# A change to a kernel

A Trainium2 kernel in raw Bass. Each change is traced through the code before it is run; then its result is given, and at the end why.

## The inputs

From the reference program:

~~~python
D_MODEL = 2048
BATCH = 1
SEQ = 256
DEPTH = 2
RET_HEAD_DIM = 256
RET_HEADS = (D_MODEL // 2) // RET_HEAD_DIM
RET_WIDTH = RET_HEADS * RET_HEAD_DIM
RET_CHUNK = 128
POOL_WINDOWS = (2, 4, 8, 16)
POOL_WIDTH = D_MODEL - RET_WIDTH
POOL_GROUP = POOL_WIDTH // len(POOL_WINDOWS)
EVEN_IN = 4 * RET_WIDTH + POOL_WIDTH
ATTN_HEAD_DIM = 64
ATTN_Q_HEADS = D_MODEL // ATTN_HEAD_DIM
ATTN_KV_HEADS = ATTN_Q_HEADS // 8
ATTN_GROUP = ATTN_Q_HEADS // ATTN_KV_HEADS
ATTN_Q_WIDTH = ATTN_Q_HEADS * ATTN_HEAD_DIM
ATTN_KV_WIDTH = ATTN_KV_HEADS * ATTN_HEAD_DIM
ODD_IN = ATTN_Q_WIDTH + 2 * ATTN_KV_WIDTH
WINDOW = 128
ATTN_BLOCK = 128
D_FF = 5632
CONV_WIDTH = 3
N_EVEN = (DEPTH + 1) // 2
N_ODD = DEPTH // 2
DEEPNORM_ALPHA = (2 * DEPTH) ** 0.25
DEEPNORM_BETA = (8 * DEPTH) ** -0.25
LN_EPS = 1e-5
kernel_name = 'hybrid_retention_pool_swa_sink_convffn'
_drawn_inputs = setup_inputs
def setup_inputs(seed: int = 0) -> dict:
    key = jax.random.key(seed)
    ks = jax.random.split(key, 16)
    def nrm(k, shape, scale):
        return jax.random.normal(k, shape, jnp.float32) * scale
    return {
        'x': nrm(ks[0], (BATCH, SEQ, D_MODEL), 1.0),
        'ln_gain': 1.0 + nrm(ks[1], (DEPTH, 2, D_MODEL), 0.02),
        'ln_bias': nrm(ks[2], (DEPTH, 2, D_MODEL), 0.02),
        'even_w_in': nrm(ks[3], (N_EVEN, D_MODEL, EVEN_IN), D_MODEL ** -0.5),
        'pool_w': nrm(ks[4], (N_EVEN, len(POOL_WINDOWS), POOL_GROUP, POOL_GROUP), POOL_GROUP ** -0.5),
        'pool_scale': 1.0 + nrm(ks[5], (N_EVEN, POOL_WIDTH), 0.1),
        'even_w_out': nrm(ks[6], (N_EVEN, D_MODEL, D_MODEL), DEEPNORM_BETA * D_MODEL ** -0.5),
        'attn_w_qkv': nrm(ks[7], (N_ODD, D_MODEL, ODD_IN), D_MODEL ** -0.5),
        'attn_b_qkv': nrm(ks[8], (N_ODD, ODD_IN), 0.02),
        'attn_sinks': nrm(ks[9], (N_ODD, ATTN_Q_HEADS), 0.5),
        'attn_w_out': nrm(ks[10], (N_ODD, ATTN_Q_WIDTH, D_MODEL), DEEPNORM_BETA * ATTN_Q_WIDTH ** -0.5),
        'ffn_w_in': nrm(ks[11], (DEPTH, D_MODEL, 2 * D_FF), D_MODEL ** -0.5),
        'ffn_conv_w': nrm(ks[12], (DEPTH, CONV_WIDTH, 2 * D_FF), CONV_WIDTH ** -0.5),
        'ffn_conv_b': nrm(ks[13], (DEPTH, 2 * D_FF), 0.02),
        'ffn_w_out': nrm(ks[14], (DEPTH, D_FF, D_MODEL), DEEPNORM_BETA * D_FF ** -0.5),
    }
def setup_inputs(seed=0):
    import zlib
    import numpy as np
    out = dict(_drawn_inputs(seed))
    spreads = {}
    factors = {'attn_b_qkv': 8.0, 'attn_sinks': 5.103, 'ffn_conv_b': 6.075}
    for name, (base, spread) in spreads.items():
        noise = np.random.default_rng([zlib.crc32(name.encode()), seed]).standard_normal(out[name].shape)
        drawn = base * np.exp(spread * noise) if base else spread * noise
        out[name] = jnp.asarray(drawn.astype(out[name].dtype))
    for name, factor in factors.items():
        out[name] = (out[name] * factor).astype(out[name].dtype)
    return out
~~~

## The kernel

This version passes the check below. Parts that the changes do not touch are left out, as marked.

~~~python
from contextlib import ExitStack
import numpy as np
import concourse.bass as bass
from concourse import mybir
F32 = mybir.dt.float32
F32R = mybir.dt.float32r
ALU = mybir.AluOpType
ACT = mybir.ActivationFunctionType
AX_X = mybir.AxisListType.X
P = 128
SEQ, D = 256, 2048
TOK = SEQ // P
KT = D // P
COLS = 512
GK = 4
KG = KT // GK
NCH = D // COLS
D_FF = 5632
FC = D_FF // COLS
FT = 2 * D_FF // P
TPC = COLS // P
CONV = 3
ALPHA = 4 ** 0.25
EPS = 1e-5
RH, RD = 4, 256
RW = RH * RD
WINDOWS = (2, 4, 8, 16)
AH, AD, KVH = 32, 64, 4
PAIRS = AH // 2
MASKED = -1e37
RAW, SPLIT, LEAD = 4, 3, 2
EVEN_COLS = [0, 512, 1024, 1536, 2048, 2560, 4096, 4608, 3072, 3584]
EVEN_OUT_KG = [2, 3, 0, 1]
ODD_COLS = [2048, 0, 512, 1024, 1536]
ODD_OUT_ORDER = [(0, 0), (0, 1), (1, 0), (1, 1), (0, 2), (1, 2), (0, 3), (1, 3)] + \
                [(n, kg) for n in (2, 3) for kg in range(KG)]
S_EVEN_IN = 0
S_EVEN_OUT = S_EVEN_IN + len(EVEN_COLS) * KG
S_FFN0 = S_EVEN_OUT + NCH * KG
FFN_GROUPS = 3 * KG * FC
S_ODD_IN = S_FFN0 + FFN_GROUPS
S_ODD_OUT = S_ODD_IN + len(ODD_COLS) * KG
S_FFN1 = S_ODD_OUT + NCH * KG
S_END = S_FFN1 + FFN_GROUPS
S_FFN = [S_FFN0, S_FFN1]
S_OUT = [S_EVEN_OUT, S_ODD_OUT]
FILL_X, FILL_RET, FILL_LN0, FILL_LN1, FILL_ATT, FILL_LN2 = 0, 8, 12, 20, 28, 36
FILL_LN = [FILL_LN0, FILL_LN1, FILL_LN2]
ATT_FILL_BANKS = [2, 3, 2, 3, 4, 5, 4, 5]
def fill_bank(n):
    if FILL_ATT <= n < FILL_LN2:
        return ATT_FILL_BANKS[n - FILL_ATT]
    return 4 + n % 4
TP_EVEN = 0
TP_FFN0 = TP_EVEN + 8
TP_ODD = TP_FFN0 + 4 * FC
TP_FFN1 = TP_ODD + 1 + KT // 2
TP_FFN = [TP_FFN0, TP_FFN1]
RET_AT = 24
POOL_AT = 32
ATT_AT = S_ODD_IN + 2 * KG
BURSTS = PAIRS + 2
LOOP_OWN = 12
class Count:
    def __init__(self):
        self.n, self.turn, self.per, self.start = 0, None, 0, 0
    def now(self):
        return self.n if self.turn is None else self.n + self.turn * self.per
    def enter(self, turn, per):
        self.turn, self.per, self.start = turn, per, self.n
    def leave(self, turns):
        assert self.n - self.start == self.per, (self.n - self.start, self.per)
        self.n, self.turn = self.start + self.per * turns, None
def build_trunk(nc, x, ln_gain, ln_bias, even_w_in, pool_w, pool_scale, even_w_out, attn_w_qkv, attn_b_qkv,
# ... lines 75 to 83 left out
    with ExitStack() as ctx:
        sb = lambda name, shape, dt=F32: ctx.enter_context(nc.sbuf_tensor(name, shape, dt))
        sem = lambda name: ctx.enter_context(nc.semaphore(name))
        xres = sb("xres", [P, TOK, D])
        T = sb("T", [P, KT, 2 * SEQ], F32R)
        raw = sb("raw", [P, RAW, GK, COLS])
        w_hi = sb("w_hi", [P, SPLIT, GK, COLS], F32R)
        w_lo = sb("w_lo", [P, SPLIT, GK, COLS], F32R)
        gT = sb("gT", [P, TPC, 2 * SEQ], F32R)
        ident = sb("ident", [P, P])
        prow = sb("prow", [FT, 8, P])
        prow2 = sb("prow2", [18, 2, P])
        taps = sb("taps", [P, 8, FT])
        qk_bias = sb("qk_bias", [P, 18])
        p_scale = sb("p_scale", [P, 8])
        stats = sb("stats", [P, TOK, NCH, 6])
        mean_var = sb("mean_var", [P, TOK, 2])
        rstd = sb("rstd", [P, TOK])
        arena = sb("arena", [P, 15232])
        used_words = [0]
        def take(*shape):
            n = int(np.prod(shape))
            a = arena[:, used_words[0]:used_words[0] + n]
            used_words[0] += n
            assert used_words[0] <= 15232, used_words[0]
            names = "abcd"[:len(shape)]
            if len(shape) > 1:
                a = a.rearrange(f"p ({' '.join(names)}) -> p {' '.join(names)}",
                                **{c: s for c, s in zip(names, shape)})
            return a
        qT = take(8, SEQ)
        kT = take(8, SEQ)
        v_nat = take(TOK, RW)
        u_nat = take(TOK, RW)
        y_nat = take(TOK, RW)
        probs = take(2, 3 * P)
        dec = take(RH, 3 * P)
        tapsw = take(4, 3 * P)
        pw = sb("pw", [P, 4, 2, 256])
        pooledT = qT
        poolT = kT
        silu_g = v_nat
# ... lines 126 to 128 left out
        used_words[0] = 0
# ... lines 130 to 133 left out
        S = take(2, 3 * P)
        PT = take(2, 3 * P)
# ... lines 136 to 140 left out
        used_words[0] = 0
# ... lines 142 to 148 left out
        ps = ctx.enter_context(nc.psum_tensor("ps", [P, 8, COLS], F32))
# ... lines 150 to 157 left out
        hi_ready = sem("hi_ready")
        lo_ready = sem("lo_ready")
        used = sem("used")
# ... lines 161 to 203 left out
        def _(sp):
            def load(s, source, turn=0):
                if not isinstance(turn, int) or s >= RAW:
                    sp.wait_ge(lo_ready, s - RAW + 1 + turn * 12)
                sp.dma_start(raw[:, s % RAW], source).then_inc(raw_landed[s % RAW], 16)
            def load_params(m):
                l, which = divmod(m, 2)
                sp.dma_start(lnp[:, 0], ln_gain[l, which:which + 1, :].to_broadcast([P, D])) \
                    .then_inc(lnp_landed, 16)
                sp.dma_start(lnp[:, 1], ln_bias[l, which:which + 1, :].to_broadcast([P, D])) \
                    .then_inc(lnp_landed, 16)
            def cols(c, n=COLS):
                return slice(c, c + n)
            def even_in(s):
                c, kg = divmod(s - S_EVEN_IN, KG)
                load(s, w_even_in[:, GK * kg:GK * kg + GK, cols(EVEN_COLS[c])])
            def hidden(l, s, c, value, turn=0):
                for kg in range(KG):
                    load(s + kg, w_ffn_in[l][:, GK * kg:GK * kg + GK, bass.ds(c * COLS + value * D_FF, COLS)],
                         turn)
            def output(l, s, c, turn=0):
                for n in range(NCH):
                    load(s + n, w_ffn_out[l][:, bass.ds(c * GK, GK), cols(n * COLS)], turn)
            def ffn(l):
                base = S_FFN[l]
                hidden(l, base, 0, 0)
                hidden(l, base + KG, 0, 1)
                sp.wait_ge(ln_chunk, NCH * (2 * l + 1))
                load_params(2 * l + 1)
                with sp.Fori(0, FC - 1) as turn:
                    s = base + 2 * KG
                    hidden(l, s, turn + 1, 0, turn)
                    output(l, s + KG, turn, turn)
                    hidden(l, s + 2 * KG, turn + 1, 1, turn)
                output(l, base + FFN_GROUPS - KG, FC - 1)
            for n in range(NCH):
                sp.dma_start(xres[:, :, cols(n * COLS)], x_t[:, :, cols(n * COLS)]).then_inc(x_landed[n], 16)
                if n < 2:
                    even_in(n)
            for n in range(2, RAW):
                even_in(n)
            sp.dma_start(prow2[0:8, 1], pool_scale[0].rearrange("(t p) -> t p", p=P)).then_inc(const_landed, 16)
            sp.dma_start(prow2[:, 0], attn_b_qkv[0, 0:18 * P].rearrange("(t p) -> t p", p=P)) \
                .then_inc(const_landed, 16)
# ... lines 248 to 264 left out
                    sp.wait_ge(t_ready, FILL_LN0)
                    load_params(0)
            ffn(0)
            for s in range(S_ODD_IN, S_ODD_OUT):
                c, kg = divmod(s - S_ODD_IN, KG)
                load(s, w_qkv[:, GK * kg:GK * kg + GK, cols(ODD_COLS[c])])
                if s == S_ODD_IN + 2:
                    sp.wait_ge(ln_chunk, NCH * 2)
                    sp.dma_start(dist, distance).then_inc(const_landed, 16)
                    sp.dma_start(v_bias, attn_b_qkv[0:1, 18 * P:20 * P].to_broadcast([P, 2 * P])) \
                        .then_inc(const_landed, 16)
            for i, (n, kg) in enumerate(ODD_OUT_ORDER):
                load(S_ODD_OUT + i, w_att_out[:, GK * kg:GK * kg + GK, cols(n * COLS)])
# ... lines 278 to 281 left out
            for n in range(NCH):
                sp.wait_ge(ln_chunk, NCH * 3 + n + 1)
                sp.dma_start(out_t[:, :, cols(n * COLS)], xres[:, :, cols(n * COLS)]).then_inc(stored, 16)
            sp.wait_ge(stored, 16 * NCH)
        @block.gpsimd
        def _(pool):
            nc.gpsimd.memset(ident[:], 0.0).then_inc(ident_ready, 1)
            pool.wait_ge(ident_ready, 1)
            nc.gpsimd.affine_select(out=ident[:], in_=ident[:], compare_op=ALU.not_equal, fill=1.0, base=0,
                                    pattern=[[-1, P]], channel_multiplier=1).then_inc(ident_ready, 1)
            def scale(fills):
                pool.wait_ge(turned, fills)
                for a in range(TOK):
                    nc.gpsimd.tensor_scalar(xres[:, a], xres[:, a], ALPHA, 1.0, ALU.mult, ALU.mult) \
                        .then_inc(scaled, 1)
            scale(FILL_X + 8)
            scale(FILL_LN0 + 8)
            scale(FILL_LN1 + 8)
            scale(FILL_LN2 + 8)
        @block.scalar
        def _(act):
            def high(s, turn=0):
                act.wait_ge(raw_landed[s % RAW], 16 * (s // RAW + 1) + turn * (16 * (12 // RAW)))
                if not isinstance(turn, int) or s >= SPLIT:
                    act.wait_ge(used, s - SPLIT + 1 + turn * 12)
                nc.scalar.activation(w_hi[:, s % SPLIT], raw[:, s % RAW], ACT.Copy).then_inc(hi_ready, 1)
            def fill_high(n, j):
                act.wait_ge(turned, n + 1)
                nc.scalar.activation(T[:, 2 * j:2 * j + 2, 0:SEQ],
                                     ps[:, fill_bank(n)].rearrange("p (t n) -> p t n", t=2),
                                     ACT.Copy).then_inc(t_hi, 1)
            def fill_all(first, s):
                for n in range(8):
                    fill_high(first + n, n)
                    if n == 1:
                        high(s + LEAD)
            def halves(n, bank, ended, turn=0):
                act.wait_ge(used, ended + turn * 12)
                if not isinstance(turn, int) or n >= 2:
                    act.wait_ge(added, n - 1 + turn * 4)
                nc.scalar.activation(half[:, n % 2], ps[:, bank:bank + 2, SEQ:2 * SEQ], ACT.Copy) \
                    .then_inc(half_out, 1)
            def ln_root(m):
                act.wait_ge(var_ready, m + 2)
                nc.scalar.activation(rstd[:], rstd[:], ACT.Sqrt).then_inc(std_ready, 1)
            high(0)
            high(1)
            fill_all(FILL_X, 0)
            for s in range(1, S_EVEN_OUT):
                c, kg = divmod(s, KG)
                if kg == 0 and 1 <= c <= 4:
                    for q in range(2):
                        halves(2 * (c - 1) + q, 4 * ((c - 1) % 2) + 2 * q, s)
                if kg == 0 and 5 <= c <= 8:
                    act.wait_ge(used, s)
                    to = (v_nat, u_nat)[(c - 5) // 2]
                    lo, b = COLS * ((c - 5) % 2), 2 * ((c - 5) % 2)
                    nc.scalar.activation(to[:, :, lo:lo + COLS], ps[:, b:b + 2], ACT.Copy).then_inc(vug_out, 1)
                if s == 4 * 9:
                    act.wait_ge(used, s)
                    act.wait_ge(ret_mixed, RH)
                    nc.scalar.activation(silu_g[:, :, 0:COLS], ps[:, 0:2], ACT.Silu).then_inc(vug_out, 1)
                high(s + LEAD)
                if s == 3:
                    act.wait_ge(params_turned, 1)
                    for l in range(2):
                        nc.scalar.activation(taps[:, 4 * l:4 * l + 4],
                                             ps[:, 4 + l, 0:4 * FT].rearrange("p (t n) -> p t n", t=4), ACT.Copy) \
                            .then_inc(params_ready, 1)
                    nc.scalar.activation(qk_bias[:], ps[:, 6, 0:18], ACT.Copy).then_inc(params_ready, 1)
                    nc.scalar.activation(p_scale[:], ps[:, 6, 32:40], ACT.Copy).then_inc(params_ready, 1)
                hd = s - (RET_AT + 2)
                if 0 <= hd < RH:
                    act.wait_ge(ret_mixed, hd + 1)
                    nc.scalar.activation(y_nat[:, :, RD * hd:RD * hd + RD],
                                         ps[:, mix_bank(hd)].rearrange("p (a n) -> p a n", a=TOK), ACT.Copy) \
                        .then_inc(ret_out, 1)
                if s == RET_AT + 6:
                    act.wait_ge(var_ready, 1)
                    nc.scalar.activation(r_std[:], r_std[:], ACT.Sqrt).then_inc(std_ready, 1)
                i = s - (POOL_AT + 1)
                if 0 <= i < 2:
                    act.wait_ge(pooled, i + 1)
                    for n in (2 * i, 2 * i + 1):
                        nc.scalar.activation(pooledT[:, 2 * n:2 * n + 2],
# ... lines 367 to 369 left out
                if 0 <= i < 2:
                    act.wait_ge(pool_mixed, i + 1)
                    for n in range(4 * i, 4 * i + 4):
                        nc.scalar.activation(poolT[:, n], ps[:, 4 + n // 2, SEQ * (n % 2):SEQ * (n % 2) + SEQ],
                                             ACT.Copy, scale=p_scale[:, n:n + 1]).then_inc(pool_out, 1)
            act.wait_ge(used, S_EVEN_OUT)
            act.wait_ge(pool_out, 8)
            for i in range(2):
                nc.scalar.activation(T[:, 8 + 4 * i:12 + 4 * i, 0:SEQ], poolT[:, 4 * i:4 * i + 4], ACT.Copy) \
                    .then_inc(pool_hi, 1)
                if i == 0:
                    nc.scalar.activation(silu_g[:, :, COLS:2 * COLS], ps[:, 2:4], ACT.Silu).then_inc(vug_out, 1)
            for n in range(4):
                fill_high(FILL_RET + n, n)
            for s in range(S_EVEN_OUT, S_FFN0):
                high(s + LEAD)
            def gelu(n, q, turn=0):
                act.wait_ge(conv_done, n + turn * 2)
                nc.scalar.activation(conv_g[:, 2 * q:2 * q + 2], conv_g[:, 2 * q:2 * q + 2], ACT.Gelu) \
                    .then_inc(gelu_out, 1)
            def gated_high(n, q, turn=0):
                act.wait_ge(gated_out, n + turn * 2)
                nc.scalar.activation(gT[:, 2 * q:2 * q + 2, 0:SEQ], gated[:, 2 * q:2 * q + 2], ACT.Copy) \
                    .then_inc(g_hi, 1)
            def feed_forward(l):
                base, tp, gp = S_FFN[l], TP_FFN[l], 2 * FC * l
                ln_root(2 * l)
                fill_all(FILL_LN[2 * l], base)
                for j in range(1, 8):
                    if j == 4:
                        for q in range(2):
                            halves(tp + q, 2 * q, base + 4)
                    high(base + j + LEAD)
                    if j in (4, 5):
                        gelu(gp + j - 3, j - 4)
                with act.Fori(0, FC - 1) as turn:
                    s = base + 2 * KG
                    for j in range(12):
                        if j == 0:
                            for q in range(2):
                                halves(tp + 2 + q, 4 + 2 * q, s, turn)
                        if j == 4:
                            for q in range(2):
                                halves(tp + 4 + q, 2 * q, s + 4, turn)
                        high(s + j + LEAD, turn)
                        if j in (0, 1):
                            gated_high(gp + 1 + j, j, turn)
                        if j in (4, 5):
                            gelu(gp + 2 + j - 3, j - 4, turn)
                end = base + FFN_GROUPS - KG
                for q in range(2):
                    halves(tp + 4 * FC - 2 + q, 4 + 2 * q, end)
                    gated_high(gp + 2 * FC - 1 + q, q)
                for s in range(end, end + KG):
                    if s + LEAD < S_END:
                        high(s + LEAD)
            feed_forward(0)
            def attention(s):
                b = s - 1 - ATT_AT
                if 0 <= b - 1 < PAIRS:
                    act.wait_ge(att_turned, b)
                    nc.scalar.activation(PT, ps[:, 6:8, 0:3 * P], ACT.Copy).then_inc(att_pt, 1)
                if 0 <= b < PAIRS:
                    act.wait_ge(att_max, b + 1)
                    for a in range(2):
                        for blk, (lo, n) in enumerate(((0, P), (P, 2 * P))):
                            nc.scalar.activation(S[:, a, lo:lo + n], S[:, a, lo:lo + n], ACT.Exp,
                                                 bias=nm[:, b, a, blk:blk + 1],
                                                 accum_out=rs[:, b, a, blk:blk + 1])
                    nc.scalar.activation(es[:, b], es[:, b], ACT.Exp).then_inc(att_exp, 1)
            ln_root(1)
            fill_all(FILL_LN1, S_ODD_IN)
            for s in range(S_ODD_IN + 1, S_FFN1):
                if s == S_ODD_IN + KG:
                    halves(TP_ODD, 0, s)
                if s == S_ODD_IN + KG + 1:
                    act.wait_ge(akv_ready, 2)
                    act.dma_start(akT[64:128, 0:KVH:2], akT[0:64, 0:KVH:2]).then_inc(key_copied, 16)
                    act.dma_start(akT[0:64, 1:KVH:2], akT[64:128, 1:KVH:2]).then_inc(key_copied, 16)
                cc = (s - S_ODD_IN) // KG - 2
                if (s - S_ODD_IN) % KG == 0 and 0 <= cc < 4:
                    for q in range(2):
                        halves(TP_ODD + 1 + 2 * cc + q, 2 * q, s)
                if s in (S_ODD_OUT, S_ODD_OUT + 1):
                    for t in (0, 1):
                        j = 2 * (s - S_ODD_OUT) + t
                        fill_high(FILL_ATT + j, j)
                if s != S_ODD_OUT + 4:
                    high(s + LEAD)
                    attention(s)
                if s == S_ODD_OUT + 4:
                    attention(s)
                    for j in (4, 5):
                        fill_high(FILL_ATT + j, j)
                    high(s + LEAD)
                if s == S_ODD_OUT + 6:
                    for j in (6, 7):
                        fill_high(FILL_ATT + j, j)
            feed_forward(1)
            ln_root(3)
        @block.vector
        def _(dve):
            own = Count()
            vec = nc.vector
            def chain(ins):
                own.n += 1
                ins.then_inc(dve_step, 1)
                dve.wait_ge(dve_step, own.now())
            def low(s, turn=0):
                dve.wait_ge(hi_ready, s + 1 + turn * 12)
                vec.tensor_tensor(w_lo[:, s % SPLIT], raw[:, s % RAW], w_hi[:, s % SPLIT].bitcast(F32),
                                  ALU.subtract).then_inc(lo_ready, 1)
            def fill_low(n, j):
                dve.wait_ge(t_hi, n + 1)
                vec.tensor_tensor(T[:, 2 * j:2 * j + 2, SEQ:2 * SEQ],
                                  ps[:, fill_bank(n)].rearrange("p (t n) -> p t n", t=2),
                                  T[:, 2 * j:2 * j + 2, 0:SEQ].bitcast(F32), ALU.subtract).then_inc(t_ready, 1)
            def pair_sum(to, n, bank, turn=0):
                dve.wait_ge(half_out, n + 1 + turn * 4)
                vec.tensor_tensor(to, ps[:, bank:bank + 2, 0:SEQ], half[:, n % 2], ALU.add).then_inc(added, 1)
            def add_chunk(n, bank, count_in, last):
                ins = vec.tensor_tensor(xres[:, :, COLS * n:COLS * n + COLS],
                                        xres[:, :, COLS * n:COLS * n + COLS], ps[:, bank:bank + 2], ALU.add)
                ins.then_inc(count_in[0], 1)
                if last:
                    dve.wait_ge(*count_in)
                    for a in range(TOK):
                        vec.bn_stats(stats[:, a, n], xres[:, a, COLS * n:COLS * n + COLS])
            def layer_norm(m, fill, s):
# ... lines 499 to 508 left out
                for q in range(NCH):
# ... lines 510 to 516 left out
                                                       lnp[:, 1, c], ALU.mult, ALU.add)
                    ins.then_inc(ln_chunk, 1)
                    if fill is not None and q >= 1:
                        for n in (2 * q - 2, 2 * q - 1):
                            fill_low(fill + n, n)
                        if q == 1:
                            low(s + LEAD)
                if fill is not None:
                    for n in (6, 7):
                        fill_low(fill + n, n)
            low(0)
            low(1)
            for n in range(8):
                fill_low(FILL_X + n, n)
                if n == 1:
                    low(LEAD)
            for s in range(1, S_EVEN_OUT):
                c, kg = divmod(s, KG)
                if kg == 0 and 1 <= c <= 4:
                    for q in range(2):
                        to = (qT, kT)[(c - 1) // 2]
                        t = TPC * ((c - 1) % 2) + 2 * q
                        pair_sum(to[:, t:t + 2], 2 * (c - 1) + q, 4 * ((c - 1) % 2) + 2 * q)
                hd = s - (RET_AT + 1)
                if 0 <= hd < RH:
                    dve.wait_ge(ret_scored, hd + 1)
                    if hd == 0:
                        dve.wait_ge(const_landed, 16 * 14)
                    vec.tensor_tensor(probs[:, hd % 2], ps[:, ret_bank(hd), 0:3 * P], dec[:, hd], ALU.mult) \
                        .then_inc(ret_probs, 1)
                low(s + LEAD)
                hd = s - (RET_AT + 2)
                if 0 <= hd < RH:
                    dve.wait_ge(ret_out, hd + 1)
                    for a in range(TOK):
                        ins = vec.bn_stats(r_stats[:, TOK * hd + a], y_nat[:, a, RD * hd:RD * hd + RD])
                    if hd == RH - 1:
# ... lines 554 to 583 left out
            for s in range(S_EVEN_OUT, S_FFN0):
                i = s - S_EVEN_OUT
                if i % KG == 0 and i:
                    n = i // KG - 1
                    dve.wait_ge(used, s)
                    dve.wait_ge(scaled, TOK)
                    add_chunk(n, 2 * (n % 2), (proj_added, n + 1), True)
                low(s + LEAD)
            dve.wait_ge(used, S_FFN0)
            add_chunk(3, 2, (proj_added, 4), True)
            def convolve(kind, q, conv, cur, bank, n, turn=0, count_in=None):
                t = 2 * q
                pair_sum(h[:, t:t + 2, CONV - 1:], n, bank, turn)
                dve.wait_ge(added, n + 1 + turn * 4)
                for k in range(CONV):
                    for i in (t, t + 1):
                        if k == 0:
                            ins = vec.tensor_scalar(conv[:, i], h[:, i, 0:SEQ], cur[:, kind, 0, i:i + 1],
                                                    cur[:, kind, 3, i:i + 1], ALU.mult, ALU.add)
                        else:
                            ins = vec.scalar_tensor_tensor(conv[:, i], h[:, i, k:k + SEQ],
                                                           cur[:, kind, k, i:i + 1], conv[:, i],
                                                           ALU.mult, ALU.add)
                    if k < CONV - 1 or kind == 1:
                        chain(ins)
                    else:
                        ins.then_inc(conv_done, 1)
            def feed_forward(l):
# ... lines 612 to 614 left out
                chain(vec.memset(h[:, :, 0:CONV - 1], 0.0))
                def current(kind, first):
                    chain(vec.tensor_copy(cur[:, kind], taps[:, 4 * l:4 * l + 4, first]))
                def value_pair(q, n, g, turn=0):
                    convolve(1, q, conv_v, cur, 4 + 2 * q, n, turn)
                    dve.wait_ge(gelu_out, g + turn * 2)
                    vec.tensor_tensor(gated[:, 2 * q:2 * q + 2], conv_v[:, 2 * q:2 * q + 2],
                                      conv_g[:, 2 * q:2 * q + 2], ALU.mult).then_inc(gated_out, 1)
                def gated_low(q, g, turn=0):
                    dve.wait_ge(g_hi, g + turn * 2)
                    vec.tensor_tensor(gT[:, 2 * q:2 * q + 2, SEQ:2 * SEQ], gated[:, 2 * q:2 * q + 2],
                                      gT[:, 2 * q:2 * q + 2, 0:SEQ].bitcast(F32), ALU.subtract) \
                        .then_inc(g_ready, 1)
                for j in range(1, 8):
                    low(base + j + LEAD)
                    if j == 4:
                        current(0, slice(0, TPC))
                    if j in (4, 5):
                        convolve(0, j - 4, conv_g, cur, 2 * (j - 4), tp + j - 4)
                with dve.Fori(0, FC - 1) as turn:
                    own.enter(turn, LOOP_OWN)
                    s = base + 2 * KG
                    for j in range(12):
                        if j == 8:
                            dve.wait_ge(used, s + 8 + turn * 12)
                            add_chunk(3, 6, (ffn_added,), False)
                        if j != 0:
                            low(s + j + LEAD, turn)
                        if j == 0:
                            current(1, bass.ds(FT // 2 + turn * TPC, TPC))
                        if j in (0, 1):
                            value_pair(j, tp + 2 + j, gp + 1 + j, turn)
                        if j == 0:
                            low(s + LEAD, turn)
                        if j in (1, 2):
                            gated_low(j - 1, gp + j, turn)
                        if j in (5, 6, 7):
                            dve.wait_ge(used, s + j + turn * 12)
                            if j == 5:
                                dve.wait_ge(scaled, TOK * (2 + 2 * l))
                            add_chunk(j - 5, 4 + 2 * ((j - 5) % 2), (ffn_added,), False)
                        if j == 4:
                            current(0, bass.ds((turn + 1) * TPC, TPC))
                        if j in (4, 5):
                            convolve(0, j - 4, conv_g, cur, 2 * (j - 4), tp + j, turn)
                    own.leave(FC - 1)
                end = base + FFN_GROUPS - KG
                current(1, slice(FT - TPC, FT))
                for q in range(2):
                    value_pair(q, tp + 4 * FC - 2 + q, gp + 2 * FC - 1 + q)
                    gated_low(q, gp + 2 * FC - 1 + q)
                for j in range(KG):
                    if j:
                        dve.wait_ge(used, end + j)
                        add_chunk(j - 1, 4 + 2 * ((j - 1) % 2), (ffn_added, outs + NCH * (FC - 1) + j), True)
                    if end + j + LEAD < S_END:
                        low(end + j + LEAD)
                dve.wait_ge(used, end + KG)
                add_chunk(3, 6, (ffn_added, outs + NCH * FC), True)
            feed_forward(0)
            def attention_max(s):
                b = s - 1 - ATT_AT
                if not 0 <= b < PAIRS:
# ... lines 678 to 691 left out
            def attention_out(s):
                b = s - 1 - ATT_AT
                if 0 <= b - 1 < PAIRS:
                    dve.wait_ge(att_exp, b)
                    chain(vec.tensor_tensor(es[:, b - 1], rs[:, b - 1], es[:, b - 1], ALU.add))
                    chain(vec.reciprocal(rinv[:, b - 1], es[:, b - 1]))
                if 0 <= b - 2 < PAIRS:
                    p = b - 2
                    dve.wait_ge(att_mixed, p + 1)
                    if b - 1 < PAIRS:
                        dve.wait_ge(att_pt, b)
                    for a in range(2):
                        o = AD * (2 * p + a)
                        ins = vec.tensor_tensor(o_nat[:, :, o:o + AD],
                                                ps[:, 6 + a, 3 * P:4 * P].rearrange("p (b n) -> p b n", b=2),
                                                rinv[:, p, a].unsqueeze(2).to_broadcast([P, 2, AD]), ALU.mult)
                    ins.then_inc(att_out, 1)
            layer_norm(1, FILL_LN1, S_ODD_IN)
            for s in range(S_ODD_IN + 1, S_FFN1):
# ... lines 711 to 744 left out
                if i in (7, 8, 12):
                    n = {7: 0, 8: 1, 12: 2}[i]
                    dve.wait_ge(used, s)
                    dve.wait_ge(scaled, TOK * 3)
                    add_chunk(n, 2 * (n % 2), (proj_added, NCH + n + 1), True)
                attention_max(s)
                if i == 4:
                    for j in (4, 5):
                        fill_low(FILL_ATT + j, j)
                low(s + LEAD)
                attention_out(s)
                if i == 6:
                    for j in (6, 7):
                        fill_low(FILL_ATT + j, j)
            dve.wait_ge(used, S_FFN1)
            add_chunk(3, 2, (proj_added, 2 * NCH), True)
            feed_forward(1)
            layer_norm(3, None, None)
        @block.tensor
        def _(pe):
            mm = nc.tensor.matmul
            def ready(s, turn=0):
                pe.wait_ge(lo_ready, s + 1 + turn * 12)
            def turned_tile(s, kg, bank, j):
                for k in range(GK):
                    t = GK * kg + k
                    c = slice(P * j, P * j + P)
                    mm(ps[:, bank], w_hi[:, s % SPLIT, k, c], T[:, t], start=kg == 0 and k == 0, stop=False)
                    ins = mm(ps[:, bank, 0:SEQ], w_lo[:, s % SPLIT, k, c], T[:, t, 0:SEQ], start=False,
                             stop=kg == KG - 1 and k == GK - 1)
                return ins
            def plain_tile(s, src, first_tile, bank, a, start, stop, c=slice(0, COLS)):
                n = c.stop - c.start
                for k in range(GK):
                    t = first_tile + k
                    x_hi = src[:, t, P * a:P * a + P]
                    x_lo = src[:, t, SEQ + P * a:SEQ + P * a + P]
                    mm(ps[:, bank, 0:n], x_hi, w_hi[:, s % SPLIT, k, c], start=start and k == 0, stop=False)
                    mm(ps[:, bank, 0:n], x_hi, w_lo[:, s % SPLIT, k, c], start=False, stop=False)
                    ins = mm(ps[:, bank, 0:n], x_lo, w_hi[:, s % SPLIT, k, c], start=False,
                             stop=stop and k == GK - 1)
                return ins
            def turn_pair(n, j, source):
                b = fill_bank(n)
                for t in range(2):
                    for a in range(TOK):
                        c = P * (2 * j + t)
                        ins = nc.tensor.transpose(ps[:, b, SEQ * t + P * a:SEQ * t + P * a + P],
                                                  source[:, a, c:c + P], ident[:])
                ins.then_inc(turned, 1)
            def turn_quarter(first, q, m):
                if m is None:
                    pe.wait_ge(x_landed[q], 16)
                else:
                    pe.wait_ge(ln_chunk, NCH * m + q + 1)
                if q >= 2 or m is not None:
                    pe.wait_ge(t_ready, first + 2 * q - 2)
                for j in (2 * q, 2 * q + 1):
                    turn_pair(first + j, j, xres)
            def first_chunk(s0, first, m, group):
                turn_quarter(first, 0, m)
                for kg in range(KG):
                    pe.wait_ge(t_ready, first + 2 * kg + 2)
                    ready(s0 + kg)
                    group(kg, 0)
                    if kg < KG - 1:
                        turn_quarter(first, kg + 1, m)
                    group(kg, 1).then_inc(used, 1)
            def turned_half(s0):
                def group(kg, part):
                    turned_tile(s0 + kg, kg, 2 * part, 2 * part)
                    return turned_tile(s0 + kg, kg, 2 * part + 1, 2 * part + 1)
                return group
# ... lines 818 to 824 left out
            nc.tensor.transpose(ps[:, 6, 0:18], prow2[:, 0], ident[0:18, 0:18])
            nc.tensor.transpose(ps[:, 6, 32:40], prow2[0:8, 1], ident[0:8, 0:8]).then_inc(params_turned, 1)
            for s in range(KG, S_EVEN_OUT):
                c, kg = divmod(s, KG)
# ... lines 829 to 839 left out
                else:
                    for a in range(TOK):
                        ins = plain_tile(s, T, GK * kg, 2 * (c % 2) + a, a, kg == 0, kg == KG - 1)
                ins.then_inc(used, 1)
                hd = s - (RET_AT + 1)
                if 0 <= hd < RH:
# ... lines 846 to 891 left out
            def projection(s, n, kg, first, last):
                for a in range(TOK):
                    ins = plain_tile(s, T, GK * kg, 2 * (n % 2) + a, a, first, last)
                ins.then_inc(used, 1)
            for i in range(NCH * KG):
                s, n, pos = S_EVEN_OUT + i, i // KG, i % KG
# ... lines 898 to 914 left out
            def feed_forward(l):
                base, tp, gp, outs = S_FFN[l], TP_FFN[l], 2 * FC * l, NCH * FC * l
                first = FILL_LN[2 * l]
                first_chunk(base, first, 2 * l, turned_half(base))
                pe.wait_ge(t_ready, first + 8)
                def hidden(s, bank, turn=0, waits=()):
                    for kg in range(KG):
                        ready(s + kg, turn)
                        for j in range(TPC):
                            if kg == 0 and waits and j % 2 == 0:
                                pe.wait_ge(*waits[j // 2])
                            ins = turned_tile(s + kg, kg, bank + j, j)
                        ins.then_inc(used, 1)
                def output(s, c4, c2, turn=0):
                    pe.wait_ge(g_ready, gp + 2 + c2)
                    for n in range(NCH):
                        if n < 2:
                            pe.wait_ge(added, tp + 3 + n + c4)
                        else:
                            pe.wait_ge(ffn_added, outs + n - 1 + c4)
                        ready(s + n, turn)
                        b = 4 + 2 * (n % 2)
                        for a in range(TOK):
                            ins = plain_tile(s + n, gT, 0, b + a, a, True, True)
                        ins.then_inc(used, 1)
                hidden(base + KG, 4)
                with pe.Fori(0, FC - 1) as turn:
                    s = base + 2 * KG
                    pe.wait_ge(added, tp + 2 + turn * 4)
                    hidden(s, 0, turn)
                    output(s + KG, turn * 4, turn * 2, turn)
                    hidden(s + 2 * KG, 4, turn, ((ffn_added, outs + 3 + turn * 4), (ffn_added, outs + 4 + turn * 4)))
                output(base + FFN_GROUPS - KG, 4 * (FC - 1), 2 * (FC - 1))
            feed_forward(0)
            def kv_half(kg, part):
                s = S_ODD_IN + kg
                if part == 0:
                    for j in range(2):
                        ins = turned_tile(s, kg, j, j)
                else:
                    for a in range(TOK):
                        ins = plain_tile(s, T, GK * kg, 2 + a, a, kg == 0, kg == KG - 1, slice(2 * P, 4 * P))
                return ins
# ... lines 958 to 1005 left out
            def turn_output(j):
                pe.wait_ge(att_out, 2 * j + 2)
                turn_pair(FILL_ATT + j, j, o_nat)
# ... lines 1009 to 1028 left out
_INS = ["x", "ln_gain", "ln_bias", "even_w_in", "pool_w", "pool_scale", "even_w_out", "attn_w_qkv", "attn_b_qkv",
# ... lines 1030 to 1043 left out
    before = np.where(j > i, j - i - P, MASKED)
# ... lines 1045 to 1047 left out
def kernel(**inputs):
# ... lines 1049 to 1052 left out
    for name in _INS:
        a = np.ascontiguousarray(inputs[name])
        arrays[name] = a
        args.append(nc.dram_tensor(name, a.shape, mybir.dt.from_np(a.dtype), kind="ExternalInput").ap())
    for name, a in shape_tables().items():
        arrays[name] = a
        args.append(nc.dram_tensor(name, a.shape, F32, kind="ExternalInput").ap())
    args.append(nc.dram_tensor("out", (1, SEQ, D), F32, kind="ExternalOutput").ap())
# ... lines 1061 to 1064 left out
~~~

## The check

Each version is built for the chip and then run in the instruction-level simulator with its race detector on. The run must end, and the outputs must be finite and agree with the reference within bounds. A version can fail by a data race, a semaphore race, a deadlock, NaN or inf, wrong values, a read of memory that it has not written, or a refusal by the build. The simulator fills memory that was never written with NaN and refuses most reads of bytes that still belong to an earlier tile. The race detector takes semaphore waits and drains, with what follows from them, as order. Queue order serves between TensorE's matmuls and transposes, except in the row-tile case below; on another engine it does not order a compute instruction's write after an earlier compute instruction's read, whatever the distance. It also counts as data races, when nothing orders them, two engines on one PSUM bank and 32-partition quadrant, reads included; two matmuls from different row tiles of one tiling mode into one bank and quadrant; and two Pool instructions in which different Q7 cores both read or both write the same 16 partitions, the cores being counted from each operand's start partition. A wait on an engine's compute instruction covers its earlier compute instructions. Most reads of SBUF or PSUM bytes last written under another tensor's name are refused, padding included.

## Change 1, to the kernel above

~~~diff
--- before.py
+++ after.py
@@ -28,7 +28,9 @@
 AH, AD, KVH = 32, 64, 4
 PAIRS = AH // 2
 MASKED = -1e37
-RAW, SPLIT, LEAD = 4, 3, 2
+ARENA = 14080
+RAW, HI, LO = 4, 4, 3
+HI_LEAD, LO_LEAD = 3, 2
 EVEN_COLS = [0, 512, 1024, 1536, 2048, 2560, 4096, 4608, 3072, 3584]
 EVEN_OUT_KG = [2, 3, 0, 1]
 ODD_COLS = [2048, 0, 512, 1024, 1536]
@@ -87,25 +89,23 @@
         xres = sb("xres", [P, TOK, D])
         T = sb("T", [P, KT, 2 * SEQ], F32R)
         raw = sb("raw", [P, RAW, GK, COLS])
-        w_hi = sb("w_hi", [P, SPLIT, GK, COLS], F32R)
-        w_lo = sb("w_lo", [P, SPLIT, GK, COLS], F32R)
+        w_hi = sb("w_hi", [P, HI, GK, COLS], F32R)
+        w_lo = sb("w_lo", [P, LO, GK, COLS], F32R)
         gT = sb("gT", [P, TPC, 2 * SEQ], F32R)
         ident = sb("ident", [P, P])
-        prow = sb("prow", [FT, 8, P])
-        prow2 = sb("prow2", [18, 2, P])
         taps = sb("taps", [P, 8, FT])
         qk_bias = sb("qk_bias", [P, 18])
         p_scale = sb("p_scale", [P, 8])
         stats = sb("stats", [P, TOK, NCH, 6])
         mean_var = sb("mean_var", [P, TOK, 2])
         rstd = sb("rstd", [P, TOK])
-        arena = sb("arena", [P, 15232])
+        arena = sb("arena", [P, ARENA])
         used_words = [0]
         def take(*shape):
             n = int(np.prod(shape))
             a = arena[:, used_words[0]:used_words[0] + n]
             used_words[0] += n
-            assert used_words[0] <= 15232, used_words[0]
+            assert used_words[0] <= ARENA, used_words[0]
             names = "abcd"[:len(shape)]
             if len(shape) > 1:
                 a = a.rearrange(f"p ({' '.join(names)}) -> p {' '.join(names)}",
@@ -116,6 +116,8 @@
         v_nat = take(TOK, RW)
         u_nat = take(TOK, RW)
         y_nat = take(TOK, RW)
+        rows = y_nat[:, 0].rearrange("p (t n) -> p t n", n=P)
+        prow, prow2 = rows[0:FT], y_nat[0:18, 1].rearrange("p (t n) -> p t n", n=P)
         probs = take(2, 3 * P)
         dec = take(RH, 3 * P)
         tapsw = take(4, 3 * P)
@@ -301,10 +303,12 @@
         @block.scalar
         def _(act):
             def high(s, turn=0):
+                if s >= S_END:
+                    return
                 act.wait_ge(raw_landed[s % RAW], 16 * (s // RAW + 1) + turn * (16 * (12 // RAW)))
-                if not isinstance(turn, int) or s >= SPLIT:
-                    act.wait_ge(used, s - SPLIT + 1 + turn * 12)
-                nc.scalar.activation(w_hi[:, s % SPLIT], raw[:, s % RAW], ACT.Copy).then_inc(hi_ready, 1)
+                if not isinstance(turn, int) or s >= HI:
+                    act.wait_ge(used, s - HI + 1 + turn * 12)
+                nc.scalar.activation(w_hi[:, s % HI], raw[:, s % RAW], ACT.Copy).then_inc(hi_ready, 1)
             def fill_high(n, j):
                 act.wait_ge(turned, n + 1)
                 nc.scalar.activation(T[:, 2 * j:2 * j + 2, 0:SEQ],
@@ -314,7 +318,7 @@
                 for n in range(8):
                     fill_high(first + n, n)
                     if n == 1:
-                        high(s + LEAD)
+                        high(s + HI_LEAD)
             def halves(n, bank, ended, turn=0):
                 act.wait_ge(used, ended + turn * 12)
                 if not isinstance(turn, int) or n >= 2:
@@ -324,8 +328,8 @@
             def ln_root(m):
                 act.wait_ge(var_ready, m + 2)
                 nc.scalar.activation(rstd[:], rstd[:], ACT.Sqrt).then_inc(std_ready, 1)
-            high(0)
-            high(1)
+            for s in range(HI_LEAD):
+                high(s)
             fill_all(FILL_X, 0)
             for s in range(1, S_EVEN_OUT):
                 c, kg = divmod(s, KG)
@@ -341,7 +345,7 @@
                     act.wait_ge(used, s)
                     act.wait_ge(ret_mixed, RH)
                     nc.scalar.activation(silu_g[:, :, 0:COLS], ps[:, 0:2], ACT.Silu).then_inc(vug_out, 1)
-                high(s + LEAD)
+                high(s + HI_LEAD)
                 if s == 3:
                     act.wait_ge(params_turned, 1)
                     for l in range(2):
@@ -382,7 +386,7 @@
             for n in range(4):
                 fill_high(FILL_RET + n, n)
             for s in range(S_EVEN_OUT, S_FFN0):
-                high(s + LEAD)
+                high(s + HI_LEAD)
             def gelu(n, q, turn=0):
                 act.wait_ge(conv_done, n + turn * 2)
                 nc.scalar.activation(conv_g[:, 2 * q:2 * q + 2], conv_g[:, 2 * q:2 * q + 2], ACT.Gelu) \
@@ -396,33 +400,32 @@
                 ln_root(2 * l)
                 fill_all(FILL_LN[2 * l], base)
                 for j in range(1, 8):
+                    high(base + j + HI_LEAD)
                     if j == 4:
                         for q in range(2):
                             halves(tp + q, 2 * q, base + 4)
-                    high(base + j + LEAD)
-                    if j in (4, 5):
-                        gelu(gp + j - 3, j - 4)
+                    if j in (5, 6):
+                        gelu(gp + j - 4, j - 5)
                 with act.Fori(0, FC - 1) as turn:
                     s = base + 2 * KG
                     for j in range(12):
+                        high(s + j + HI_LEAD, turn)
                         if j == 0:
                             for q in range(2):
                                 halves(tp + 2 + q, 4 + 2 * q, s, turn)
                         if j == 4:
                             for q in range(2):
                                 halves(tp + 4 + q, 2 * q, s + 4, turn)
-                        high(s + j + LEAD, turn)
-                        if j in (0, 1):
-                            gated_high(gp + 1 + j, j, turn)
-                        if j in (4, 5):
-                            gelu(gp + 2 + j - 3, j - 4, turn)
+                        if j in (1, 2):
+                            gated_high(gp + j, j - 1, turn)
+                        if j in (5, 6):
+                            gelu(gp + 2 + j - 4, j - 5, turn)
                 end = base + FFN_GROUPS - KG
                 for q in range(2):
                     halves(tp + 4 * FC - 2 + q, 4 + 2 * q, end)
                     gated_high(gp + 2 * FC - 1 + q, q)
                 for s in range(end, end + KG):
-                    if s + LEAD < S_END:
-                        high(s + LEAD)
+                    high(s + HI_LEAD)
             feed_forward(0)
             def attention(s):
                 b = s - 1 - ATT_AT
@@ -455,13 +458,13 @@
                         j = 2 * (s - S_ODD_OUT) + t
                         fill_high(FILL_ATT + j, j)
                 if s != S_ODD_OUT + 4:
-                    high(s + LEAD)
+                    high(s + HI_LEAD)
                     attention(s)
                 if s == S_ODD_OUT + 4:
                     attention(s)
                     for j in (4, 5):
                         fill_high(FILL_ATT + j, j)
-                    high(s + LEAD)
+                    high(s + HI_LEAD)
                 if s == S_ODD_OUT + 6:
                     for j in (6, 7):
                         fill_high(FILL_ATT + j, j)
@@ -476,8 +479,12 @@
                 ins.then_inc(dve_step, 1)
                 dve.wait_ge(dve_step, own.now())
             def low(s, turn=0):
+                if s >= S_END:
+                    return
                 dve.wait_ge(hi_ready, s + 1 + turn * 12)
-                vec.tensor_tensor(w_lo[:, s % SPLIT], raw[:, s % RAW], w_hi[:, s % SPLIT].bitcast(F32),
+                if not isinstance(turn, int) or s >= LO:
+                    dve.wait_ge(used, s - LO + 1 + turn * 12)
+                vec.tensor_tensor(w_lo[:, s % LO], raw[:, s % RAW], w_hi[:, s % HI].bitcast(F32),
                                   ALU.subtract).then_inc(lo_ready, 1)
             def fill_low(n, j):
                 dve.wait_ge(t_hi, n + 1)
@@ -520,7 +527,7 @@
                         for n in (2 * q - 2, 2 * q - 1):
                             fill_low(fill + n, n)
                         if q == 1:
-                            low(s + LEAD)
+                            low(s + LO_LEAD)
                 if fill is not None:
                     for n in (6, 7):
                         fill_low(fill + n, n)
@@ -529,7 +536,7 @@
             for n in range(8):
                 fill_low(FILL_X + n, n)
                 if n == 1:
-                    low(LEAD)
+                    low(LO_LEAD)
             for s in range(1, S_EVEN_OUT):
                 c, kg = divmod(s, KG)
                 if kg == 0 and 1 <= c <= 4:
@@ -544,7 +551,7 @@
                         dve.wait_ge(const_landed, 16 * 14)
                     vec.tensor_tensor(probs[:, hd % 2], ps[:, ret_bank(hd), 0:3 * P], dec[:, hd], ALU.mult) \
                         .then_inc(ret_probs, 1)
-                low(s + LEAD)
+                low(s + LO_LEAD)
                 hd = s - (RET_AT + 2)
                 if 0 <= hd < RH:
                     dve.wait_ge(ret_out, hd + 1)
@@ -588,7 +595,7 @@
                     dve.wait_ge(used, s)
                     dve.wait_ge(scaled, TOK)
                     add_chunk(n, 2 * (n % 2), (proj_added, n + 1), True)
-                low(s + LEAD)
+                low(s + LO_LEAD)
             dve.wait_ge(used, S_FFN0)
             add_chunk(3, 2, (proj_added, 4), True)
             def convolve(kind, q, conv, cur, bank, n, turn=0, count_in=None):
@@ -626,7 +633,7 @@
                                       gT[:, 2 * q:2 * q + 2, 0:SEQ].bitcast(F32), ALU.subtract) \
                         .then_inc(g_ready, 1)
                 for j in range(1, 8):
-                    low(base + j + LEAD)
+                    low(base + j + LO_LEAD)
                     if j == 4:
                         current(0, slice(0, TPC))
                     if j in (4, 5):
@@ -638,21 +645,18 @@
                         if j == 8:
                             dve.wait_ge(used, s + 8 + turn * 12)
                             add_chunk(3, 6, (ffn_added,), False)
-                        if j != 0:
-                            low(s + j + LEAD, turn)
-                        if j == 0:
-                            current(1, bass.ds(FT // 2 + turn * TPC, TPC))
-                        if j in (0, 1):
-                            value_pair(j, tp + 2 + j, gp + 1 + j, turn)
-                        if j == 0:
-                            low(s + LEAD, turn)
-                        if j in (1, 2):
-                            gated_low(j - 1, gp + j, turn)
                         if j in (5, 6, 7):
                             dve.wait_ge(used, s + j + turn * 12)
                             if j == 5:
                                 dve.wait_ge(scaled, TOK * (2 + 2 * l))
                             add_chunk(j - 5, 4 + 2 * ((j - 5) % 2), (ffn_added,), False)
+                        low(s + j + LO_LEAD, turn)
+                        if j == 0:
+                            current(1, bass.ds(FT // 2 + turn * TPC, TPC))
+                        if j in (0, 1):
+                            value_pair(j, tp + 2 + j, gp + 1 + j, turn)
+                        if j in (2, 3):
+                            gated_low(j - 2, gp + j - 1, turn)
                         if j == 4:
                             current(0, bass.ds((turn + 1) * TPC, TPC))
                         if j in (4, 5):
@@ -667,8 +671,7 @@
                     if j:
                         dve.wait_ge(used, end + j)
                         add_chunk(j - 1, 4 + 2 * ((j - 1) % 2), (ffn_added, outs + NCH * (FC - 1) + j), True)
-                    if end + j + LEAD < S_END:
-                        low(end + j + LEAD)
+                    low(end + j + LO_LEAD)
                 dve.wait_ge(used, end + KG)
                 add_chunk(3, 6, (ffn_added, outs + NCH * FC), True)
             feed_forward(0)
@@ -751,7 +754,7 @@
                 if i == 4:
                     for j in (4, 5):
                         fill_low(FILL_ATT + j, j)
-                low(s + LEAD)
+                low(s + LO_LEAD)
                 attention_out(s)
                 if i == 6:
                     for j in (6, 7):
@@ -769,8 +772,8 @@
                 for k in range(GK):
                     t = GK * kg + k
                     c = slice(P * j, P * j + P)
-                    mm(ps[:, bank], w_hi[:, s % SPLIT, k, c], T[:, t], start=kg == 0 and k == 0, stop=False)
-                    ins = mm(ps[:, bank, 0:SEQ], w_lo[:, s % SPLIT, k, c], T[:, t, 0:SEQ], start=False,
+                    mm(ps[:, bank], w_hi[:, s % HI, k, c], T[:, t], start=kg == 0 and k == 0, stop=False)
+                    ins = mm(ps[:, bank, 0:SEQ], w_lo[:, s % LO, k, c], T[:, t, 0:SEQ], start=False,
                              stop=kg == KG - 1 and k == GK - 1)
                 return ins
             def plain_tile(s, src, first_tile, bank, a, start, stop, c=slice(0, COLS)):
@@ -779,9 +782,9 @@
                     t = first_tile + k
                     x_hi = src[:, t, P * a:P * a + P]
                     x_lo = src[:, t, SEQ + P * a:SEQ + P * a + P]
-                    mm(ps[:, bank, 0:n], x_hi, w_hi[:, s % SPLIT, k, c], start=start and k == 0, stop=False)
-                    mm(ps[:, bank, 0:n], x_hi, w_lo[:, s % SPLIT, k, c], start=False, stop=False)
-                    ins = mm(ps[:, bank, 0:n], x_lo, w_hi[:, s % SPLIT, k, c], start=False,
+                    mm(ps[:, bank, 0:n], x_hi, w_hi[:, s % HI, k, c], start=start and k == 0, stop=False)
+                    mm(ps[:, bank, 0:n], x_hi, w_lo[:, s % LO, k, c], start=False, stop=False)
+                    ins = mm(ps[:, bank, 0:n], x_lo, w_hi[:, s % HI, k, c], start=False,
                              stop=stop and k == GK - 1)
                 return ins
             def turn_pair(n, j, source):
~~~

### Trace

1. The diff, hunk by hunk.
 - Constants: `ARENA = 14080`; SPLIT/LEAD become `HI, LO = 4, 3` and `HI_LEAD, LO_LEAD = 3, 2`.
 - SBUF: `w_hi` gets 4 slots and `w_lo` keeps 3. `prow` and `prow2` lose their own tensors and become views of `y_nat`. The arena shrinks.
 - `high`: slot s%4, wait `used >= s-3`, early return at `S_END`. Its call sites move from s+2 to s+3, including the initial ones and `fill_all`.
 - ScalarE feed_forward: `high` moves before `halves`; `gelu` and `gated_high` move one j later.
 - `low`: a new wait on `used`, slot s%3 of `w_lo`, slot s%4 of `w_hi`, early return.
 - DVE loop: `add_chunk` moves before `low`; `gated_low` moves to j 2 and 3.
 - TensorE: `w_hi` indexed s%HI, `w_lo` indexed s%LO.

2. Space. `w_hi` grows by 4·512·4 = 8192 bytes per partition. `prow` frees 4096, `prow2` 1024, and the arena 1152·4 = 4608. The net is 1536 bytes less, so the total shrinks. The first layout takes 5·2048 + 768 + 1536 + 1536 = 14080, exactly ARENA. The other arena layouts are only partly printed, so whether one of them passes 14080 cannot be read.

3. Do `prow` and `prow2` collide with `y_nat`? `y_nat[:, 0]` has 1024 words, viewed as 8×128, and `rows[0:FT]` is 88 partitions, the old shape. `prow2` sits in `y_nat[0:18, 1]`, and its uses take t = 0 and 1. The first visible write of `y_nat` is ScalarE's at s = RET_AT+2 = 26. ScalarE has by then passed `act.wait_ge(params_turned, 1)` at s = 3, which follows the transposes. Both views carry the name arena. The parameter loads for `prow` are in unprinted lines. The visible order holds.

4. Does the slot reuse hold? `high(s)` overwrites the slot of s-4 and waits `used >= s-3`, so group s-4 is consumed. `low(s)` overwrites the `w_lo` slot of s-3 and waits `used >= s-2`, so group s-3 is consumed. `load(s)` waits `lo_ready >= s-3`, so `low(s-4)` has read raw, and that `low` had itself waited for `high(s-4)`. Slots repeat over the 12 groups of a turn, as 12 divides by 4 and by 3. Matching the semaphores: raw_landed adds 48 per turn, used 12. No overwrite is exposed.

5. Does each group get exactly one `high`? At the start come 0, 1, 2, then `fill_all` does 3, then s = 1 gives 4. In FFN 0, `fill_all` gives base+3, j = 1..7 gives base+4..base+10, and the loop's first turn starts at base+11. Its tenth turn ends at base+8+11+3+108 = base+130. The end gives base+131..base+134, that is S_ODD_IN+0..+2, since FFN_GROUPS = 132. Next, `fill_all(FILL_LN1, S_ODD_IN)` does `high(S_ODD_IN+3)`. The count is continuous.

6. The moved loop pieces. `gated_high` at j = 1, 2 waits `gated_out` from `value_pair` at j = 0, 1; `gated_low` at j = 2, 3 waits `g_hi` from it. TensorE's `output` at group offset 4 needs `g_ready`, produced before DVE reaches j = 4. In between, DVE's `low(s+5)` at j = 3 needs `used` through offset 2, which belongs to the hidden groups and does not need `g_ready`. At j = 5, `add_chunk` precedes `low(s+7)`; it needs `used >= s+5`, which the `low` at the same j would need too. No cycle appears here.

7. Since ScalarE now reaches one group further, can any `high(s+3)` meet a load that SP holds behind some other wait? SP's waits between loads are the places to test.
 - At the start, loads 0..3 are issued without a `lo_ready` wait, so `high(2)` and `high(3)` are served.
 - In `ffn(l)`, all of base..base+7 are loaded before `sp.wait_ge(ln_chunk, NCH * (2 * l + 1))`. `fill_all` asks only for base+3.
 - In the odd input, SP does `load(S_ODD_IN+2)` and then, `if s == S_ODD_IN + 2`, `sp.wait_ge(ln_chunk, NCH * 2)`, which is `ln_chunk >= 8`. Only after that, and two constant DMAs, does it issue `load(S_ODD_IN+3)`.

8. Who raises `ln_chunk` to 8? Each pass of `for q in range(NCH)` in `layer_norm` increments it once. `layer_norm(0)` ends at 4, agreeing with FFN 0's wait for 4, so `layer_norm(1)` raises it 5, 6, 7, 8 at q = 0, 1, 2, 3. The value 8 needs DVE to reach q = 3.

9. What does DVE need on the way to q = 3? At q = 1 it runs `fill_low` for fills 20 and 21, then `low(S_ODD_IN + 2)`, whose `high` was issued at the end of FFN 0. At q = 2 it raises `ln_chunk` to 7 and then runs `fill_low(22, 2)`, which does `dve.wait_ge(t_hi, 23)`. The 23rd `t_hi` comes from ScalarE's `fill_high(22, 2)`.

10. Where is ScalarE then? In `fill_all(FILL_LN1, S_ODD_IN)` it does `fill_high(20, 0)` and `fill_high(21, 1)`, and at n = 1 `high(S_ODD_IN + HI_LEAD)`, that is `high(S_ODD_IN+3)`. That one waits on `raw_landed[(S_ODD_IN+3) % RAW]` for the load of step 7. `fill_high(22, 2)` stands after it in ScalarE's stream, and the wait blocks that stream.

11. The cycle is then closed. SP waits for `ln_chunk` 8 before issuing `load(S_ODD_IN+3)`. DVE has `ln_chunk` at 7 and waits for `t_hi` 23. ScalarE has `t_hi` at 22 and waits for `load(S_ODD_IN+3)`. Could another engine supply any of these? `ln_chunk` is raised only in `layer_norm`, `t_hi` here only by `fill_high`, and this group's raw slot is filled only by SP's `load`. None can. With the old lead of 2, the same place asked for `high(S_ODD_IN+2)`, whose load is issued before SP's wait.

12. Other SP holds. `load_params(0)` behind `t_ready >= FILL_LN0` sits among unprinted lines, so its place relative to the loads cannot be judged. In the tail, SP waits `ln_chunk` only after all loads, and the `S_END` returns cover the extra calls.

13. Weighing. The slot arithmetic, aliasing and loop moves closed. The cycle of step 11 depends on program order and semaphore counts alone, so it is met on every schedule once the second layer norm begins. The unseen arena layouts are the only place where an earlier refusal could hide, and nothing printed shows one. The forecast is a deadlock at the odd layer's first fill.

Verdict before the run: it deadlocks (chance of passing: 3 in 100).

### Result

The version deadlocked.

~~~text
DeadlockException: Deadlock detected!
simulate(): machine quiescent with 19 timeline(s) still parked — deadlock:
  core 0 I-1031: parked on SemWait { wait: SyncWait { sync_type: semaphore, id: 103, ant_name: Some("raw_landed3"), wait_mode: sem_ge_imm, wait_value: Some(768), wait_reg: None }, receive_overhead_ns: 4 }
  core 0 I-2191: parked on SemWait { wait: SyncWait { sync_type: semaphore, id: 118, ant_name: Some("t_hi"), wait_mode: sem_ge_imm, wait_value: Some(23), wait_reg: None }, receive_overhead_ns: 7 }
  core 0 I-324: parked on SemWait { wait: SyncWait { sync_type: semaphore, id: 139, ant_name: Some("ln_chunk"), wait_mode: sem_ge_imm, wait_value: Some(8), wait_reg: None }, receive_overhead_ns: 0 }
  core 0 I-558: parked on SemWait { wait: SyncWait { sync_type: semaphore, id: 117, ant_name: Some("turned"), wait_mode: sem_ge_imm, wait_value: Some(28), wait_reg: None }, receive_overhead_ns: 35 }
[cut]
~~~

## Trying a fix

Step 11 found this cycle. `raw_landed3` at 768 is ScalarE waiting for `load(S_ODD_IN+3)`, `t_hi` at 23 is DVE in `fill_low(22, 2)`, and `ln_chunk` at 8 is SP's hold. `turned` at 28 is not part of it; the message is cut.

~~~diff
--- before.py
+++ after.py
@@ -271,5 +271,5 @@
                 c, kg = divmod(s - S_ODD_IN, KG)
                 load(s, w_qkv[:, GK * kg:GK * kg + GK, cols(ODD_COLS[c])])
-                if s == S_ODD_IN + 2:
+                if s == S_ODD_IN + 3:
                     sp.wait_ge(ln_chunk, NCH * 2)
                     sp.dma_start(dist, distance).then_inc(const_landed, 16)
~~~

`load(S_ODD_IN+3)` now precedes SP's hold and needs only `lo_ready >= S_ODD_IN`, which the end of FFN 0 gives. The constant DMAs keep their wait, order and counts, and no space changes. The next `high` comes after `fill_all`, so it cannot block this norm. The chief risk is a left-out SP hold in the odd output loads that meets the longer lead in the same way, or a fault behind the first. Chance of passing: 76 in 100.

The patched version passed the check.

The run bears out the trace's cycle, and no second fault shows; the patched version was not run on a chip. The patch cures it and keeps both leads, all counts and the constants' wait for `ln_chunk`. It gives up only issuing `dist` and `v_bias` ahead of `load(S_ODD_IN+3)`. Asking for that `high` after the last fill in `fill_all` would also break the cycle, untested. The left-out hold feared in the forecast did not stop the run.

## Why change 1 failed

The rule comes from the code: an engine runs its stream in order past its waits, so a load held behind a count must not be needed for that count to be reached. Before the change, LEAD 2 made ScalarE ask there only for the group loaded ahead of SP's wait.

A chip would hang too: the Trainium skill, on debugging hangs, names an unsatisfiable set of semaphore waits as a cause.

The trace in hindsight. The forecast was right. Steps 7 to 11 decided it and hold.

Step 5 is false in "base+131..base+134, that is S_ODD_IN+0..+2": those are four groups, and with S_ODD_IN = base + 132 they are S_ODD_IN-1 to S_ODD_IN+2. The continuity it claims still holds, as the next is S_ODD_IN+3.

Steps 2, 12 and 13 left the unseen arena layouts and the place of `load_params(0)` open. The patched version keeps both, so the check accepts them, along with the `prow` views and the moved loop pieces.

To carry over. When a prefetch lead grows, find every wait that the loading engine makes between two loads, and check that no stream waits for a load after it before doing the work on which that wait depends.
